# A change to a kernel

A Trainium2 kernel in Tile. Each change is traced through the code before it is run; then its result is given, and at the end why.

## The inputs

From the reference program:

~~~python
D_MODEL = 1024
BATCH = 1
SEQ = 512
DEPTH = 1
RET_HEADS = 8
RET_DK = 128
RET_DV = 256
RET_CHUNK = 128
ROPE_BASE = 10000.0
CONV_CH = D_MODEL
CONV_WIDTH = 31
D_FF = 2816
LN_EPS = 1e-5
QK_W = RET_HEADS * RET_DK
V_W = RET_HEADS * RET_DV
SPLIT_POINTS = tuple(int(p) for p in np.cumsum([QK_W, QK_W, V_W, V_W, CONV_CH, CONV_CH, D_MODEL]))
IN_W = 2 * QK_W + 2 * V_W + 2 * CONV_CH + 2 * D_MODEL
_first_inputs = first_inputs
_narrow_inputs = first_inputs
A_HEADS = 4
A_DK = 128
A_DV = 128
A_CHUNK = 64
A_W = A_HEADS * A_DK
A_V = A_HEADS * A_DV
B_HEADS = 8
B_GROUPS = 2
B_HD = 64
B_Q = B_HEADS * B_HD
B_KV = B_GROUPS * B_HD
CMP_LEN = 32
CMP_STRIDE = 16
CMP_HIDDEN = 256
SEL_LEN = 64
SEL_TOP = 16
N_LOCAL = 2
WINDOW = 512
Q_BLOCK = 128
C_HEADS = 8
C_HD = 64
C_W = C_HEADS * C_HD
C_DECAY_LORA = 64
C_AAA_LORA = 64
C_GATE_LORA = 128
LNX_EPS = 64e-5
REL_BUCKETS = 32
REL_MAX_DIST = 128
D_FF_2 = -(-8 * D_MODEL // (3 * 256)) * 256
N_BRANCH = 3
BRANCH_W = 512
def setup_inputs(seed=0):
    out = dict(first_inputs(seed))
    for name, value in second_inputs(seed + 1).items():
        if name != "x":
            out[name + "_2"] = value
    for name, value in third_inputs(seed + 2).items():
        if name != "x":
            out[name + "_3"] = value
    return out
def setup_inputs(seed=0):
    import zlib
    import numpy as np
    out = dict(_drawn_inputs(seed))
    spreads = {}
    factors = {}
    for name, (base, spread) in spreads.items():
        noise = np.random.default_rng([zlib.crc32(name.encode()), seed]).standard_normal(out[name].shape)
        drawn = base * np.exp(spread * noise) if base else spread * noise
        out[name] = __import__('jax').numpy.asarray(drawn.astype(out[name].dtype))
    for name, factor in factors.items():
        out[name] = (out[name] * factor).astype(out[name].dtype)
    return out
~~~

## The kernel

This version passes the check below. Parts that the changes do not touch are left out, as marked.

~~~python
import math
from contextlib import ExitStack
import numpy as np
import concourse.bass as bass
import concourse.tile as tile
from concourse import mybir
F32 = mybir.dt.float32
F32R = mybir.dt.float32r
U8 = mybir.dt.uint8
AF = mybir.ActivationFunctionType
ALU = mybir.AluOpType
AX = mybir.AxisListType.X
PSUM = bass.MemoryType.PSUM
T = 512
# ... lines 15 to 17 left out
TK = [slice(c * 128, c * 128 + 128) for c in range(4)]
class Net:
    def __init__(self, ctx, tc, A, nblk=76):
        self.tc, self.nc, self.A = tc, tc.nc, A
        nc = self.nc
        self.cp = ctx.enter_context(tc.tile_pool(name="cp", bufs=1))
        self.bp = ctx.enter_context(tc.tile_pool(name="bp", bufs=nblk))
        self.wp = ctx.enter_context(tc.tile_pool(name="wp", bufs=3))
        self.sp = ctx.enter_context(tc.tile_pool(name="sp", bufs=4))
        self.pp = ctx.enter_context(tc.tile_pool(name="pp", bufs=1, space=PSUM))
        self.dp = ctx.enter_context(tc.tile_pool(name="dp", bufs=1, space=bass.MemoryType.DRAM))
        self.ones = self.cp.tile([128, 128], F32, name="ones")
# ... lines 30 to 32 left out
        t = self.cp.tile([128, 192], F32, name="ident")
        nc.sync.dma_start(out=t, in_=A["ident"])
        self.ident, self.eye = t[:, :128], t[:, 128:]
        self.vecs = self.cp.tile([128, A["vecs"].shape[1]], F32, name="vecs")
        nc.sync.dma_start(out=self.vecs, in_=A["vecs"])
        self.done = set()
# ... lines 39 to 68 stand in the diff
        self.banks -= n
# ... lines 70 to 72 left out
    def blk(self, name="b", dt=F32, shape=None):
        return self.bp.tile(shape or [128, 512], dt, tag="B", name=name)
    def small(self, shape, name, bufs=4, dt=F32):
        return self.sp.tile(shape, dt, tag=name, name=name, bufs=bufs)
    def mm_ps(self, name="mm"):
        return self.pp.tile([128, 512], F32, tag="mm", name=name, bufs=3)
    def sm_ps(self, name="sm"):
        return self.pp.tile([128, 512], F32, tag="sm", name=name, bufs=4)
    def pair_ps(self, name):
        ps = self.mm_ps if self.banks >= 2 else self.sm_ps
# ... lines 83 to 88 stand in the diff
        self.nc.scalar.copy(hi, src)
        self.nc.vector.tensor_tensor(lo, src, hi, op=ALU.subtract)
        return hi, lo
    def split_scaled(self, src, scale, name="s"):
# ... lines 93 to 95 left out
        self.nc.vector.scalar_tensor_tensor(lo, src, scale, hi.bitcast(F32), op0=ALU.mult, op1=ALU.subtract)
        return hi, lo
    def wpiece(self, src):
        nc = self.nc
        n = src.shape[1]
        raw = self.wp.tile([128, n], F32, tag="wr", name="wr")
        nc.sync.dma_start(out=raw, in_=src)
        hi = self.wp.tile([128, n], F32R, tag="wh", name="wh")
        lo = self.wp.tile([128, n], F32R, tag="wl", name="wl")
        nc.scalar.copy(hi, raw)
        self.pieces += 1
        e = nc.gpsimd if self.pool_lo and self.pieces % self.pool_lo == 0 else nc.vector
        e.tensor_tensor(lo, raw, hi, op=ALU.subtract)
        return hi, lo
    def mm3(self, out, a, b, start, stop):
        mm = self.nc.tensor.matmul
        mm(out, a[0], b[0], start=start, stop=False)
        mm(out, a[0], b[1], start=False, stop=False)
        mm(out, a[1], b[0], start=False, stop=stop)
# ... lines 115 to 121 stand in the diff
        outs = [self.mm_ps() if i < 2 else self.sm_ps() for i in range(len(waps))]
        pieces = {}
        def step(i, k):
            if k % 8 == 0:
                pieces[i] = self.wpiece(waps[i][:, k * 128:min(K, k + 8) * 128])
            w, s = pieces[i], slice((k % 8) * 128, (k % 8) * 128 + 128)
            self.mm3(outs[i], (w[0][:, s], w[1][:, s]), xs[k], k == 0, k == K - 1)
        if outer:
# ... lines 130 to 142 stand in the diff
        yield from self.take(3)
        outs = [self.mm_ps() if i < 3 else self.sm_ps() for i in range(4)]
        K, n = len(xs), wap.shape[2] // 2
        for k in range(K):
            if k % 2 == 0:
                h, l = self.wpiece(wap[k // 2])
            s = slice((k % 2) * n, (k % 2) * n + n)
# ... lines 150 to 169 stand in the diff
        r = self.small([128, src.shape[1]], "rp")
        self.nc.gpsimd.tensor_tensor(r, src, self.mhalf[:, :src.shape[1]], op=ALU.pow)
# ... lines 172 to 174 left out
    def layer_norm_add(self, m, x):
# ... lines 176 to 193 left out
        if m < 4:
            total("S", x, 0)
            if m == 3:
# ... lines 197 to 199 left out
                bc = self.tok_bcast(mc)
# ... lines 201 to 209 left out
    def layer_norm_out(self, eps, g, b, func=None, split=True):
        nc, L = self.nc, self.ln
        st = self.tok_stat([L["Sd"], L["Q"]])
# ... lines 213 to 220 left out
        R = self.tok_bcast(r, "R")
        M = self.tok_bcast(mr, "M")
# ... lines 223 to 240 left out
        st = self.tok_stat([self.Q if Q is None else Q])
# ... lines 242 to 245 left out
        st = self.tok_stat([Q])
# ... lines 247 to 251 left out
    def rms_out(self, x, eps, w, sh=None):
        nc = self.nc
        R = self.rms_end(eps)
# ... lines 255 to 267 left out
    def rms_final(self, x, eps, w):
        R = self.rms_end(eps)
# ... lines 270 to 275 left out
    def ffn(self, h, gate, up, down, nf, scale, resid):
        nc = self.nc
        hid, sgs = [], {}
        def done(i, up_, ps):
            if not up_:
                sgs[i] = self.blk("sg")
                nc.scalar.activation(sgs[i], ps, AF.Silu)
            else:
                hd = self.blk("hd")
                nc.vector.scalar_tensor_tensor(hd, ps, scale, sgs.pop(i), op0=ALU.mult, op1=ALU.mult)
                hid.append(self.split(hd, "hid"))
        todo = [(j, u) for j in range(nf) for u in (0, 1)]
        while todo:
            g = todo[:1 if hid or sgs else 3]
            del todo[:len(g)]
            ps = yield from self.fm([(up if u else gate)[i] for i, u in g], h, len(g) > 1)
            for (i, u), p in zip(g, ps):
                done(i, u, p)
        for m in range(8):
            ps = yield from self.fm([down[m]], hid)
            resid(m, ps[0])
    def to_fm(self, y, nb, name="yf"):
# ... lines 298 to 304 stand in the diff
        for m in range(8):
# ... lines 306 to 309 left out
    def resid_ln(self, h):
        nc = self.nc
        self.layer_norm_begin()
        def resid(m, ps):
            t = self.blk("t")
            nc.vector.scalar_tensor_tensor(t, h[m][1].bitcast(F32), ALPHA, ps, op0=ALU.mult, op1=ALU.add)
            nc.vector.scalar_tensor_tensor(t, h[m][0].bitcast(F32), ALPHA, t, op0=ALU.mult, op1=ALU.add)
            self.layer_norm_add(m, t)
        return resid
    def bias1(self, m, r=slice(0, 128)):
        return self.vec("b_in_fm", m)[r]
    def mix1_products(self, h, M):
        nc, A = self.nc, self.A
        v_ = nc.vector
# ... lines 324 to 327 left out
        wf = A["w_in_fm"]
# ... lines 329 to 335 left out
        for hd in range(8):
            if hd % 2 == 0:
# ... lines 338 to 351 left out
                vv = []
# ... lines 353 to 365 left out
            for e in range(2):
                sg = M["g", hd, e] = self.blk("sg")
# ... lines 368 to 402 left out
        merged = []
# ... lines 404 to 410 left out
    def mix1_retention(self, M):
        nc, A = self.nc, self.A
        v_ = nc.vector
        for hd in range(8):
# ... lines 415 to 418 left out
            q, k, vv = M.pop(("q", hd)), M.pop(("k", hd)), M["v", hd // 2]
            P = []
            for c in range(4):
                n = T - 128 * c
                sc = self.sm_ps("sc")
# ... lines 424 to 446 left out
            R = yield from self.rms_row(1e-5, 256, qq[0])
# ... lines 448 to 453 left out
    def mix1_conv(self, M, nd=21):
        nc = self.nc
        v_ = nc.vector
        self.layer_norm_begin()
        for hd in range(8):
            yield f"u{hd}"
            u = M.pop(("u", hd))
            tap = lambda j: self.vec("conv_k", 31 * hd + j)
            acc, acc2 = self.blk("acc"), self.blk("acc2")
            v_.tensor_scalar(acc, u[:, :T], tap(0), self.vec("conv_b", hd), op0=ALU.mult, op1=ALU.add)
            nc.scalar.mul(acc2, u[:, nd:nd + T], tap(nd))
            j2 = nd + 1
            for j in range(1, nd):
                v_.scalar_tensor_tensor(acc, u[:, j:j + T], tap(j), acc, op0=ALU.mult, op1=ALU.add)
                if j % 2 == 1 and j2 < 31:
                    t = self.blk("ct")
                    nc.scalar.mul(t, u[:, j2:j2 + T], tap(j2))
                    nc.gpsimd.tensor_tensor(acc2, acc2, t, op=ALU.add)
                    j2 += 1
                if j % 2 == 0:
                    yield 2.6
            assert j2 == 31
            v_.tensor_tensor(acc, acc, acc2, op=ALU.add)
            self.layer_norm_add(hd, acc)
            yield 1.0
        yield 5.0
        M["conv"] = self.layer_norm_out(1e-5, "conv_ln_g", "conv_ln_b", AF.Silu)
        self.mark("conv")
    def out_proj(self, w, xs, resid):
        for m in range(8):
            ps = yield from self.fm([w[m]], xs)
            resid(m, ps[0])
# ... lines 486 to 500 stand in the diff
    def side2(self):
        nc, A = self.nc, self.A
        v_ = nc.vector
# ... lines 504 to 509 left out
        cs = self.cp.tile([128, 8], F32, name="cs")
        nc.scalar.activation(cs, self.vec("c_2", 0, 8), AF.Silu)
        self.ada = self.cp.tile([128, 48], F32, name="ada")
        for g in range(12):
            acc = self.blk("aa")
            for k in range(8):
                w = self.blk("aw")
                nc.sync.dma_start(out=w, in_=A["ada_w"][g, k])
                if k == 0:
                    v_.tensor_scalar(acc, w, cs[:, 0:1], None, op0=ALU.mult)
                else:
                    v_.scalar_tensor_tensor(acc, w, cs[:, k:k + 1], acc, op0=ALU.mult, op1=ALU.add)
# ... lines 522 to 528 stand in the diff
        self.n2 = self.cp.tile([128, 8], F32, name="n2")
        v_.scalar_tensor_tensor(self.n2, self.ada[:, 32:40], 1.0, self.vec("norm2", 0, 8), op0=ALU.add, op1=ALU.mult)
# ... lines 531 to 534 left out
    def toeplitz(self, table, onehot, n, name, masked):
        nc, A = self.nc, self.A
        rows = 33 if masked else 32
        tb = self.small([rows, 8], "tb", 1)
        if masked:
            nc.vector.memset(tb[32:33], -1e30)
        nc.sync.dma_start(out=tb[:32], in_=A[table])
        d = self.dp.tile([8, 128, n], F32, name=name)
        for i in range(0, n, 512):
            w = min(512, n - i)
            v = self.blk("tv")
# ... lines 546 to 570 stand in the diff
            m = self.blk("mask", U8, [128, 4, 512])
            for l in range(4):
# ... lines 573 to 585 stand in the diff
            f, na, lf, k = self.blk("f"), self.blk("na"), self.blk("lf"), self.blk("k")
            nc.scalar.copy(f, ps[1])
            v_.scalar_tensor_tensor(na, f, -1.0, f, op0=ALU.mult, op1=ALU.min)
            nc.scalar.activation(na, na, AF.Exp)
            nc.scalar.activation(na, na, AF.Ln, bias=1.0)
# ... lines 591 to 607 stand in the diff
                    mm(pe[:, TK[c]], lhsT=lh[:, TK[c]], rhs=mats[l], start=True, stop=False)
                    mm(pe[:, TK[c]], lhsT=ll[:, TK[c]], rhs=mats[l], start=False, stop=True)
# ... lines 610 to 632 left out
            ei, es = e, level(8)
# ... lines 634 to 653 left out
            for t in range(4):
                src = [(0, a0[:, TK[t - 1]])] if t > 0 else []
# ... lines 656 to 662 left out
            sq, ob = self.blk("sq"), self.blk("ob")
            nc.scalar.square(sq, o)
            nc.scalar.mul(ob, o, self.vec("hgrn_norm_w", hd))
            yield 1.0
            R = yield from self.rms_row(1e-5, 128, sq)
# ... lines 668 to 674 stand in the diff
        nc.gpsimd.memset(pad[:, :1], 0.0)
        nc.scalar.copy(pad[:, 1:T + 1], ps)
        o = self.blk("sh")
# ... lines 678 to 687 stand in the diff
        nc.sync.dma_start(out=g2, in_=A["rw_g2"])
        nc.sync.dma_start(out=w0, in_=A["rw_w0"].partition_broadcast(128))
        t = self.blk("lv")
        lv = self.blk("lv8", U8, [128, 2, 6, 64])
        for i in range(2):
            nc.sync.dma_start(out=t[:, :384], in_=A["rw_levels"][:, 384 * i:384 * i + 384])
            nc.gpsimd.tensor_copy(lv[:, i].rearrange("p l t -> p (l t)"), t[:, :384])
        ps = yield from self.fm([wf[self.CWA], wf[self.CG]], h, True)
        wa = self.token_shift(ps[0], 12)
# ... lines 697 to 702 stand in the diff
            mm(p, lhsT=wa[:64, TK[c]], rhs=lora[:64], start=True, stop=True)
            t = self.blk("sg")
            v_.tensor_tensor(t, p, w0, op=ALU.add)
# ... lines 706 to 727 stand in the diff
        a = self.blk("a")
# ... lines 729 to 733 left out
        mm(p, lhsT=g2[:, col], rhs=gs, start=True, stop=True)
# ... lines 735 to 737 left out
        st = self.sm_ps("st")
# ... lines 739 to 745 left out
        pb, pa, pt = self.sm_ps("pb"), self.sm_ps("pa"), self.sm_ps("pt")
# ... lines 747 to 756 left out
        sc = self.small([128, 8], "sc", 2)
# ... lines 758 to 760 left out
        bc = self.sm_ps("bc")
        for c in range(4):
            mm(bc[:, TK[c]], lhsT=rx[:, TK[c]], rhs=self.ident, start=True, stop=True)
        v_.tensor_tensor(kk, kk, bc, op=ALU.mult)
        ka = self.blk("ka")
        nc.gpsimd.tensor_scalar(ka, a, -1.0, self.vec("rw_k_a", b), op0=ALU.add, op1=ALU.mult)
        v_.scalar_tensor_tensor(k, ka, 1.0, k, op0=ALU.add, op1=ALU.mult)
# ... lines 768 to 770 left out
        mm(p, lhsT=self.hones, rhs=bo, start=True, stop=True)
        bv = self.blk("bv")
        v_.tensor_tensor(bv, v, p, op=ALU.mult)
        yield 2.0
        p = self.sm_ps("vt")
# ... lines 776 to 782 left out
        v_.tensor_tensor(rho, c8(r), c8(e1), op=ALU.mult)
        v_.tensor_tensor(alp, c8(kk), c8(e0), op=ALU.mult)
        ak = self.blk("ak")
        v_.scalar_tensor_tensor(ak, a, -1.0, kk, op0=ALU.mult, op1=ALU.mult)
        KB = []
# ... lines 788 to 796 left out
        ps = [self.sm_ps("P") for _ in range(2)]
# ... lines 798 to 800 left out
        for w in range(2):
            v_.tensor_tensor(NLT[H2[w]], c8(ps[w])[H2[1 - w]], mask[1][H2[1 - w]], op=ALU.mult)
            v_.tensor_tensor(KA[H2[w]], c8(ps[w])[H2[w]], mask[1][H2[w]], op=ALU.mult)
        yield 3.0
        KT = []
# ... lines 806 to 812 stand in the diff
        yield 1.0
        ps = [self.sm_ps("P") for _ in range(2)]
        for c, w in both:
            mm(ps[w][:, 64 * c:64 * c + 64], lhsT=KB[c][H2[w]], rhs=rho[H2[w], c], start=True, stop=True)
        P = [c8(self.blk("P")) for _ in range(2)]
# ... lines 818 to 833 left out
        at = kept(halves(alp, unit, "at"), "at")
# ... lines 835 to 845 left out
        for l in range(4, -1, -1):
            Z = kept(halves(NL, at_(W), "z"), "Z")
# ... lines 848 to 850 left out
            if l:
                yield 1.0
                pt = halves(Z, at_(Tm), "xt")
# ... lines 854 to 869 left out
        p = c8(self.sm_ps("pm"))
        for c, w in both[2:14]:
            u = H2[1 - w]
            mm(p[H2[w], c], lhsT=G[u, c], rhs=KT[c][w][u], start=True, stop=True)
# ... lines 874 to 880 stand in the diff
            v_.scalar_tensor_tensor(S[:, c + 1], p[:, c], sc[:, c:c + 1], S[:, c + 1], op0=ALU.mult, op1=ALU.add)
            yield 1.0
        p = c8(self.sm_ps("pu"))
        for c, w in both[2:]:
            mm(p[H2[1 - w], c], lhsT=GT[H2[w], c], rhs=S[H2[w], c], start=True, stop=True)
# ... lines 886 to 889 left out
        py = [self.sm_ps("py")[:, :256].rearrange("p (n e) -> p n e", n=4) for _ in range(2)]
# ... lines 891 to 897 left out
        sm = self.small([128, 4, 2], "sm8", 2)
# ... lines 899 to 907 left out
        v_.tensor_reduce(s2, c8(sq), axis=AX, op=ALU.add)
        v_.tensor_scalar(s2, s2, 1.0 / 64, 64e-5, op0=ALU.mult, op1=ALU.add)
        rs = self.rpow(s2)
        v_.tensor_tensor(c8(y), c8(y), rs.unsqueeze(2).to_broadcast([128, 8, 64]), op=ALU.mult)
# ... lines 912 to 928 stand in the diff
            t = self.blk("gate")
            self.nc.scalar.activation(t, ps[0], AF.Sigmoid)
            self.nc.sync.dma_start(out=out[i], in_=t)
    def compress(self, ps, pe, w1):
        nc, A = self.nc, self.A
# ... lines 934 to 936 left out
        xv = [t[:, :496].rearrange("p (j g n) -> p j g n", j=8, g=2) for t in xp]
        for g in range(2):
            x2 = self.blk("x2")
# ... lines 940 to 943 left out
            for jj in range(2):
                nc.vector.tensor_tensor(xv[jj][:, :, g], v[:, :, jj:jj + 31],
                                        peb[:, 8 * jj:8 * jj + 8].unsqueeze(2).to_broadcast([128, 8, 31]), op=ALU.add)
        p = [self.sm_ps("ch"), self.sm_ps("ch")]
        for j in range(16):
            if j % 2 == 0:
                w = self.blk("w1")
# ... lines 951 to 967 stand in the diff
        ps = yield from self.fm([wf[self.BVC]], h)
# ... lines 969 to 971 left out
        kc = self.small([128, 32], "kc", 1)
        p, p2 = self.sm_ps("kc"), self.sm_ps("vc")
        vd = self.blk("vd").rearrange("p (g c e) -> p g c e", g=2, c=4)
# ... lines 975 to 987 left out
        q, ks, vv = [], [], []
# ... lines 989 to 991 left out
        for m in (self.BKS, self.BKW):
            ps = yield from self.fm([wf[m]], h)
            ks.append(self.split(ps[0], "ks"))
        ps = yield from self.tm(A["w2_vg"], h)
        for p in ps:
            t = self.blk("vv")
# ... lines 998 to 1003 stand in the diff
                for g in range(2):
                    self.toeplitz_rows(st["R"][g], self.bias2, i + 4 * g, 640, 512)
            sm, R = st["sm"], st["R"]
# ... lines 1007 to 1010 left out
            es = []
# ... lines 1012 to 1023 left out
            pts, ets = [], []
            for g in range(2):
                if c < 2 and g:
                    pts.append(pts[0][:, n:])
# ... lines 1028 to 1034 stand in the diff
                ets = [t, t[:, n:]]
            else:
                for g in range(2):
                    t = self.blk("et")
                    (nc.scalar.copy if g else v_.tensor_copy)(t[:, :n], pts[g][:, :n])
# ... lines 1040 to 1055 left out
        def compressed(i, R, sm):
            sc = self.small([128, 2, 4, 32], "cs", 2)
            nc.gpsimd.memset(sc, -1e30)
            ps = [self.sm_ps("cs") for _ in range(2)]
# ... lines 1060 to 1072 left out
            v_.tensor_tensor(sc, sc, mx.unsqueeze(3).to_broadcast([128, 2, 4, 32]), op=ALU.subtract)
            nc.scalar.activation(sc, sc, AF.Exp)
            v_.tensor_reduce(sm[:, 0].rearrange("p c g -> p g c"), sc, axis=AX, op=ALU.add)
            v_.tensor_scalar(sm[:, 0], sm[:, 0], 1e-30, None, op0=ALU.max)
# ... lines 1077 to 1083 stand in the diff
            for g in range(2):
                mm(o[:, g], lhsT=ct[:, TK[g]], rhs=vd[:, g], start=True, stop=True)
            t = self.blk("ao")
            nc.scalar.copy(t.rearrange("p (c g e) -> p g c e", c=4, g=2), o)
            return t
        def final(i, sm, acc):
# ... lines 1090 to 1094 left out
            for br in range(3):
                w = sm[:, br].rearrange("p c g -> p (c g)").unsqueeze(2).to_broadcast([128, 8, 64])
                v_.tensor_tensor(v8(acc[br]), v8(acc[br]), w, op=ALU.mult)
            nc.gpsimd.tensor_tensor(acc[0], acc[0], acc[1], op=ALU.add)
            nc.gpsimd.tensor_tensor(acc[0], acc[0], acc[2], op=ALU.add)
            for _ in range(2):
# ... lines 1101 to 1107 stand in the diff
                st = {}
# ... lines 1109 to 1112 left out
    def resid_into(self, src, out, dst, scale):
        nc = self.nc
        def resid(m, ps):
            t = self.blk("xr")
            nc.sync.dma_start(out=t, in_=src[m])
            if scale is None:
                nc.vector.tensor_tensor(t, t, ps, op=ALU.add)
            else:
                nc.vector.scalar_tensor_tensor(t, ps, scale(m), t, op0=ALU.mult, op1=ALU.add)
            self.rms_add(t)
            if dst is not None:
                nc.sync.dma_start(out=dst[m], in_=t)
            out.append(t)
        return resid
    def merge2(self, i, y, gates, merged, waits=()):
        nc = self.nc
        for w in waits:
            yield w
        xs = []
        if isinstance(y, list):
            xs = y
        else:
            for m in range(4):
                t = self.blk("y")
                nc.sync.dma_start(out=t, in_=y[m])
                xs.append(self.split(t, "y"))
        for m in range(8):
            t = self.blk("gate")
            nc.sync.dma_start(out=t, in_=gates[8 * i + m])
            ps = yield from self.fm([self.A["w_branch"][i, m]], xs)
            nc.vector.tensor_tensor(t, t, ps[0], op=ALU.mult)
            if m in merged:
                nc.gpsimd.tensor_tensor(merged[m], merged[m], t, op=ALU.add)
            else:
                merged[m] = t
    def marked(self, gen, name):
        yield from gen
        self.mark(name)
    def run2(self, x):
        nc, A = self.nc, self.A
        scratch = lambda n, name: self.dp.tile([n, 128, T], F32, name=name)
        xd, xd2, gd, yc, ya = (scratch(n, s) for n, s in ((8, "xd2"), (8, "xd3"), (24, "gd"), (4, "ycd"), (4, "yad")))
        self.rms_begin()
        for m in range(8):
            self.rms_add(x[m])
# ... lines 1158 to 1191 stand in the diff
        v_ = nc.vector
        lq = self.small([32, 4], "lq", 1)
# ... lines 1194 to 1200 stand in the diff
        v_.tensor_tensor(nlam, le[:, 1:], le[:, :1], op=ALU.subtract)
        init = 0.8 - 0.6 * math.exp(0.0)
        v_.tensor_scalar(nlam, nlam, -init, None, op0=ALU.add)
        rows = N["rows"] = self.blk("rows")
        nc.sync.dma_start(out=rows[:, :192], in_=A["rows3"].partition_broadcast(128))
# ... lines 1206 to 1210 left out
        wf = A["w3_fm"]
# ... lines 1212 to 1218 left out
            v_.tensor_tensor(t, t, u, op=ALU.add)
# ... lines 1220 to 1226 stand in the diff
            N["qa", b], N["ka", b] = self.split_scaled(ps[0], 32 ** -0.5, "qa"), self.split(ps[1], "ka")
            self.mark(f"qa{b}")
        ps = yield from self.tm(A["w3_kv"], h)
        vb = N["vb"] = []
# ... lines 1231 to 1239 left out
        ps = yield from self.tm(A["w3_qb"], h)
# ... lines 1241 to 1248 left out
        ps = yield from self.tm(A["w3_va"], h)
# ... lines 1250 to 1262 left out
    def head_rms(self, dst, src, n, eps=1e-6):
# ... lines 1264 to 1270 left out
        nc.vector.tensor_tensor(dst, src, r.unsqueeze(2).to_broadcast([128, n, 64]), op=ALU.mult)
# ... lines 1272 to 1290 stand in the diff
            live.append(u)
            for g in list(reversed(live)):
                r = yield from self.one(g)
                if r:
                    live.remove(g)
# ... lines 1296 to 1308 left out
    def diff_attention(self, N, out):
        nc = self.nc
        v_ = nc.vector
        v8 = lambda t: t.rearrange("p (n e) -> p n e", n=8)
        def unit(b, c, e, st):
            yield f"qa{b}"
            R = self.blk("R3")
# ... lines 1316 to 1320 left out
            es = []
# ... lines 1322 to 1332 left out
            et = self.turned_rows(es[0])
# ... lines 1334 to 1347 left out
                nc.gpsimd.tensor_tensor(v8(o), v8(o), N["rows"][:, :64].unsqueeze(1).to_broadcast([128, 8, 64]),
                                        op=ALU.mult)
# ... lines 1350 to 1360 left out
    def gqa_attention(self, N, out):
        nc = self.nc
        v_ = nc.vector
        yield "gqa"
        def unit(i, c, st):
            ps = self.pair_ps("s")
            es = []
# ... lines 1368 to 1399 left out
    def run3(self, x, out):
        nc, A = self.nc, self.A
        xd = [self.dp.tile([8, 128, T], F32, name=f"xd{i}") for i in (4, 5, 6)]
        self.rms_begin()
        for m in range(8):
            self.rms_add(x[m])
            nc.sync.dma_start(out=xd[0][m], in_=x[m])
        w = lambda n: (lambda m: self.vec(n, m))
# ... lines 1408 to 1415 stand in the diff
            yield "ob"
            for m in range(8):
                t = self.blk("part")
                nc.sync.dma_start(out=t, in_=xd[1][m])
# ... lines 1420 to 1440 stand in the diff
        x = self.run1(self.side2())
        x = self.run2(x)
        self.run3(x, out)
def pack_fm(w):
    k, n = w.shape
# ... lines 1446 to 1470 left out
def shape_consts():
    C = {"ident": np.concatenate([np.eye(128), np.tile(np.eye(64), (2, 1))], axis=1)}
# ... lines 1473 to 1481 left out
    M = np.zeros((128, 9, 128))
# ... lines 1483 to 1506 left out
    oh = np.zeros((33, 640))
# ... lines 1508 to 1512 left out
    oh = np.zeros((32, 1024))
# ... lines 1514 to 1522 left out
    cs = np.repeat(np.cos(ang), 2, axis=1)
# ... lines 1524 to 1601 left out
~~~

## The check

Each version is built for the chip and then run in the instruction-level simulator with its race detector on. The run must end, and the outputs must be finite and agree with the reference within bounds. A version can fail by a data race, a semaphore race, a deadlock, NaN or inf, wrong values, a read of memory that it has not written, or a refusal by the build. The simulator fills memory that was never written with NaN and refuses most reads of bytes that still belong to an earlier tile. Tile gives a tile its slot at its first write; tiles of one tag take their slots in the order in which the code first writes them, while other ready work may be reordered; a deadlock over slots is found when the kernel is built. The race detector takes semaphore waits and drains, with what follows from them, as order. Queue order serves between TensorE's matmuls and transposes, except in the row-tile case below; on another engine it does not order a compute instruction's write after an earlier compute instruction's read, whatever the distance. It also counts as data races, when nothing orders them, two engines on one PSUM bank and 32-partition quadrant, reads included; two matmuls from different row tiles of one tiling mode into one bank and quadrant; and two Pool instructions in which different Q7 cores both read or both write the same 16 partitions, the cores being counted from each operand's start partition. A wait on an engine's compute instruction covers its earlier compute instructions. Most reads of SBUF or PSUM bytes last written under another tensor's name are refused, padding included.

## Change 1, to the kernel above

~~~diff
--- before.py
+++ after.py
@@ -39,30 +39,35 @@
         self.banks = 3
         self.pool_lo = 0
         self.pieces = 0
+        self.cost = 0.0
     def mark(self, *names):
         self.done.update(names)
-    def run(self, *streams):
-        now = 0.0
-        live = [[s[1], s[0], None] if isinstance(s, tuple) else [0.0, s, None] for s in streams]
+    def run(self, chains, fillers=()):
+        clock = 0.0
+        live = [[0.0, g, None, i < len(chains)] for i, g in enumerate([*chains, *fillers])]
         while live:
-            ready = []
+            able = []
             for s in live:
                 if s[2] is not None and (s[2] in self.done if isinstance(s[2], str) else s[2] <= self.banks):
-                    s[2], s[0] = None, max(s[0], now)
+                    s[2], s[0] = None, max(s[0], clock)
                 if s[2] is None:
-                    ready.append(s)
-            assert ready, [s[2] for s in live]
-            s = min(ready, key=lambda s: s[0])
-            now = max(now, s[0])
+                    able.append(s)
+            assert able, [s[2] for s in live]
+            ready = [s for s in able if s[0] <= clock]
+            s = min((s for s in ready if s[3]), key=lambda s: s[0], default=None) or (
+                ready[0] if ready else min(able, key=lambda s: s[0]))
+            start = clock = max(clock, s[0])
+            self.cost = 0.0
             try:
                 r = next(s[1])
             except StopIteration:
                 live.remove(s)
-                continue
-            if isinstance(r, (str, int)):
+                r = 0.0
+            clock += self.cost
+            if isinstance(r, float):
+                s[0] = max(clock, start + r)
+            else:
                 s[2] = r
-            else:
-                s[0] += r
     def take(self, n):
         while self.banks < n:
             yield n
@@ -83,6 +88,17 @@
         return [ps(name) for _ in range(2)]
     def ch_ps(self, name="ch"):
         return self.pp.tile([128, 512], F32, tag="ch", name=name, bufs=1)
+    def mm(self, out, lhsT, rhs, start=True, stop=True):
+        n = math.prod(rhs.shape[1:])
+        if rhs.dtype == F32R:
+            c = n / 2400
+        else:
+            c = n / 600 + max(0.02, 0.13 - n / 1200)
+        self.cost += c * (0.75 if lhsT.shape[0] <= 64 else 1.0)
+        self.nc.tensor.matmul(out, lhsT, rhs, start=start, stop=stop)
+    def turn(self, out, src):
+        self.cost += 0.11
+        self.nc.tensor.transpose(out, src, self.ident)
     def split(self, src, name="s"):
         hi = self.blk(name + "h", F32R)
         lo = self.blk(name + "l", F32R)
@@ -115,7 +131,7 @@
     def mm3s(self, outs, a, b):
         for i, (x, y) in enumerate(((0, 0), (0, 1), (1, 0))):
             for o, p, q in zip(outs, a, b):
-                self.nc.tensor.matmul(o, p[x], q[y], start=i == 0, stop=i == 2)
+                self.mm(o, p[x], q[y], start=i == 0, stop=i == 2)
     def fm(self, waps, xs, outer=False):
         K, n = len(xs), min(len(waps), 2)
         yield from self.take(n)
@@ -130,13 +146,13 @@
             for k in range(K):
                 for i in range(len(waps)):
                     step(i, k)
-                yield 0.65 * len(waps)
+                yield 0.0
         else:
             for i in range(len(waps)):
                 for k in range(K):
                     step(i, k)
                     if k % 2 == 1 or k == K - 1:
-                        yield 1.3
+                        yield 0.0
         self.banks += n
         return outs
     def tm(self, wap, xs):
@@ -150,20 +166,20 @@
             for c in range(4):
                 self.mm3(outs[c][:, :n], (xs[k][0][:, TK[c]], xs[k][1][:, TK[c]]), (h[:, s], l[:, s]),
                          k == 0, k == K - 1)
-            yield 2.6 * n / 512
+            yield 0.0
         self.banks += 3
         return outs
     def tok_stat(self, accs):
         st = self.sm_ps("st")
         for a, acc in enumerate(accs):
             for c in range(4):
-                self.nc.tensor.matmul(st[:, a * 4 + c:a * 4 + c + 1], lhsT=acc[:, TK[c]],
+                self.mm(st[:, a * 4 + c:a * 4 + c + 1], lhsT=acc[:, TK[c]],
                                       rhs=self.ones[:, 0:1], start=True, stop=True)
         return st
     def tok_bcast(self, col, name="bc"):
         bc = self.sm_ps(name)
         for c in range(4):
-            self.nc.tensor.matmul(bc[:, TK[c]], lhsT=col[:, c:c + 1].to_broadcast([128, 128]),
+            self.mm(bc[:, TK[c]], lhsT=col[:, c:c + 1].to_broadcast([128, 128]),
                                   rhs=self.ident, start=True, stop=True)
         return bc
     def rpow(self, src):
@@ -298,7 +314,7 @@
         for f in range(nb):
             p = self.sm_ps("fm")
             for c in range(4):
-                self.nc.tensor.transpose(p[:, TK[c]], y[c][:, TK[f]], self.ident)
+                self.turn(p[:, TK[c]], y[c][:, TK[f]])
             yield p
     def load_x(self):
         h = []
@@ -486,15 +502,15 @@
     def run1(self, side):
         A = self.A
         h = self.load_x()
-        self.run(self.ffn(h, A["ffn1_w_gate"], A["ffn1_w_up"], A["ffn1_w_down"], 22, 0.5, self.resid_ln(h)), side)
+        self.run([side], [self.ffn(h, A["ffn1_w_gate"], A["ffn1_w_up"], A["ffn1_w_down"], 22, 0.5, self.resid_ln(h))])
         h = self.layer_norm_out(1e-5, "ln1_g", "ln1_b")
         M = {}
         self.pool_lo = 3
-        self.run(self.mix1_products(h, M), self.mix1_retention(M), self.mix1_conv(M))
+        self.run([self.mix1_retention(M), self.mix1_conv(M)], [self.mix1_products(h, M)])
         self.pool_lo = 0
-        self.run(self.out_proj(A["w_out"], M["out"], self.resid_ln(h)))
+        self.run([self.out_proj(A["w_out"], M["out"], self.resid_ln(h))])
         h = self.layer_norm_out(1e-5, "ln2_g", "ln2_b")
-        self.run(self.ffn(h, A["ffn2_w_gate"], A["ffn2_w_up"], A["ffn2_w_down"], 22, 0.5, self.resid_ln(h)))
+        self.run([self.ffn(h, A["ffn2_w_gate"], A["ffn2_w_up"], A["ffn2_w_down"], 22, 0.5, self.resid_ln(h))])
         return self.layer_norm_out(1e-5, "ln3_g", "ln3_b", split=False)
     AQ, AF_, AG, BQ, BKC, BVC, BKS, BKW = 0, 4, 8, 12, 16, 17, 18, 19
     CR, CK, CV, CWA, CG, GATES = 20, 24, 28, 32, 33, 34
@@ -522,7 +538,7 @@
                 yield 2.6
             ps = self.ch_ps("ada")
             for j in range(4):
-                nc.tensor.matmul(ps[:, j:j + 1], lhsT=acc[:, TK[j]], rhs=self.ones[:, 0:1], start=True, stop=True)
+                self.mm(ps[:, j:j + 1], lhsT=acc[:, TK[j]], rhs=self.ones[:, 0:1], start=True, stop=True)
             v_.tensor_tensor(self.ada[:, 4 * g:4 * g + 4], ps[:, :4], self.vec("ada_b", 4 * g, 4), op=ALU.add)
         self.n1 = self.cp.tile([128, 8], F32, name="n1")
         v_.scalar_tensor_tensor(self.n1, self.ada[:, 8:16], 1.0, self.vec("norm1", 0, 8), op0=ALU.add, op1=ALU.mult)
@@ -546,25 +562,24 @@
             oh = self.blk("oh")
             nc.sync.dma_start(out=oh[:rows, :w], in_=A[onehot][:, i:i + w])
             ps = self.ch_ps("tp")
-            nc.tensor.matmul(ps[:8, :w], lhsT=tb, rhs=oh[:rows, :w], start=True, stop=True)
+            self.mm(ps[:8, :w], lhsT=tb, rhs=oh[:rows, :w], start=True, stop=True)
             nc.vector.tensor_copy(v[:8, :w], ps[:8, :w])
             nc.sync.dma_start(out=d[:, :, i:i + w], in_=v[:8, :w].unsqueeze(1).to_broadcast([8, 128, w]))
         return d
     def toeplitz_rows(self, dst, d, hd, n, w, at=0):
         base = d[hd]
         self.nc.sync.dma_start(out=dst, in_=bass.AP(base.tensor, base.offset + 127 + at, [[n - 1, 128], [1, w]]))
-    def hgrn(self, h, out):
+    def hgrn_products(self, h, H):
         nc, A = self.nc, self.A
         v_ = nc.vector
-        mm = nc.tensor.matmul
         wf = A["w2_fm"]
-        mats = []
+        mats = H["mats"] = []
         for i in range(3):
             t, m = self.blk("hm"), self.blk("mats", F32R)
             nc.sync.dma_start(out=t[:, :384], in_=A["hgrn_mats"][:, 384 * i:384 * i + 384])
             nc.scalar.copy(m[:, :384], t[:, :384])
             mats += [m[:, 128 * j:128 * j + 128] for j in range(3)]
-        masks = []
+        masks = H["masks"] = []
         for i in range(2):
             t = self.blk("hm")
             nc.sync.dma_start(out=t, in_=A["hgrn_mask"][:, 512 * i:512 * i + 512])
@@ -573,13 +588,9 @@
                 nc.gpsimd.tensor_copy(m[:, l].rearrange("p (c t) -> p c t", c=4),
                                       t[:, TK[l]].unsqueeze(1).to_broadcast([128, 4, 128]))
                 masks.append(m[:, l])
-        ps = yield from self.tm(A["w2_i"], h)
-        vt = []
-        for c in range(4):
-            t = self.blk("vt")
-            nc.scalar.copy(t, ps[c])
-            vt.append(t)
         for hd in range(4):
+            if hd > 1:
+                yield f"hgrn{hd - 1}"
             ps = yield from self.fm([wf[self.AQ + hd], wf[self.AF_ + hd]], h)
             q = self.blk("q")
             nc.scalar.activation(q, ps[0], AF.Silu)
@@ -591,17 +602,36 @@
             v_.scalar_tensor_tensor(lf, f, 0.0, na, op0=ALU.min, op1=ALU.subtract)
             v_.tensor_tensor(k, lf, f, op=ALU.subtract)
             nc.scalar.activation(k, k, AF.Exp)
+            yield 5.0
             pt = self.sm_ps("lt")
             for c in range(4):
-                nc.tensor.transpose(pt[:, TK[c]], lf[:, TK[c]], self.ident)
+                self.turn(pt[:, TK[c]], lf[:, TK[c]])
             lh, ll = self.blk("lh", F32R), self.blk("ll", F32R)
             nc.scalar.copy(lh, pt)
             v_.tensor_tensor(ll, pt, lh, op=ALU.subtract)
-            att = self.blk("att")
-            nc.gpsimd.memset(att, 0.0)
             ps = yield from self.fm([wf[self.AG + hd]], h)
             sg = self.blk("sg")
             nc.scalar.activation(sg, ps[0], AF.Sigmoid)
+            H[hd] = q, k, lh, ll, sg
+            if hd == 0:
+                ps = yield from self.tm(A["w2_i"], h)
+                vt = H["vt"] = []
+                for c in range(4):
+                    t = self.blk("vt")
+                    nc.scalar.copy(t, ps[c])
+                    vt.append(t)
+            self.mark(f"head{hd}")
+    def hgrn(self, H, out):
+        nc = self.nc
+        v_ = nc.vector
+        mm = self.mm
+        for hd in range(4):
+            yield f"head{hd}"
+            self.mark(f"hgrn{hd}")
+            mats, masks, vt = H["mats"], H["masks"], H["vt"]
+            q, k, lh, ll, sg = H.pop(hd)
+            att = self.blk("att")
+            nc.gpsimd.memset(att, 0.0)
             def level(l):
                 pe = self.sm_ps("pe")
                 for c in range(4):
@@ -668,7 +698,8 @@
             nc.gpsimd.tensor_tensor(ob, ob, sg, op=ALU.mult)
             v_.tensor_tensor(ob, ob, R, op=ALU.mult)
             nc.sync.dma_start(out=out[hd], in_=ob)
-            yield 1.0
+        H.clear()
+        yield 1.0
     def token_shift(self, ps, m):
         nc = self.nc
         pad = self.small([128, T + 30], "pad", 2)
@@ -678,10 +709,10 @@
         nc.vector.tensor_tensor(o, pad[:, :T], pad[:, 1:T + 1], op=ALU.subtract)
         nc.vector.scalar_tensor_tensor(o, o, self.vec("rw_mu", m), pad[:, 1:T + 1], op0=ALU.mult, op1=ALU.add)
         return o
-    def rwkv_begin(self, h, R):
+    def rwkv_products(self, h, R):
         nc, A = self.nc, self.A
         v_ = nc.vector
-        mm = nc.tensor.matmul
+        mm = self.mm
         wf = A["w2_fm"]
         lora, g2, w0 = self.blk("lora"), self.blk("g2"), self.blk("w0")
         nc.sync.dma_start(out=lora, in_=A["rw_lora"])
@@ -697,6 +728,8 @@
         gs = self.token_shift(ps[1], 13)
         nc.scalar.activation(wa[:64], wa[:64], AF.Tanh)
         nc.scalar.activation(gs, gs, AF.Sigmoid)
+        ps = yield from self.fm([wf[self.CR], wf[self.CK]], h)
+        R[0] = [self.token_shift(ps[0], 0), self.token_shift(ps[1], 4)]
         sg = []
         for c in range(4):
             p = self.sm_ps("w")
@@ -706,22 +739,27 @@
             nc.scalar.activation(t, t, AF.Sigmoid)
             sg.append(t)
         R.update(lora=lora, g2=g2, wa=wa, gs=gs, sg=sg, lv=lv)
-        self.mark("rw")
-    def rwkv_pair(self, h, R, b, out):
-        nc, A = self.nc, self.A
+        for b in range(4):
+            if b:
+                if b > 1:
+                    yield f"rwkv{b - 1}"
+                ps = yield from self.fm([wf[self.CR + b], wf[self.CK + b]], h)
+                R[b] = [self.token_shift(ps[0], b), self.token_shift(ps[1], 4 + b)]
+            ps = yield from self.fm([wf[self.CV + b]], h)
+            R[b].append(self.token_shift(ps[0], 8 + b))
+            self.mark(f"pair{b}")
+    def rwkv_pair(self, R, b, out):
+        nc = self.nc
         v_ = nc.vector
-        mm = nc.tensor.matmul
-        wf = A["w2_fm"]
+        mm = self.mm
         DK = math.exp(-0.5)
         col = TK[b]
-        yield "rw"
+        yield f"pair{b}"
+        self.mark(f"rwkv{b}")
         lora, g2, wa, gs, sg, lv = (R[n] for n in ("lora", "g2", "wa", "gs", "sg", "lv"))
         c8 = lambda t: t.rearrange("p (c t) -> p c t", c=8)
         both = [(c, w) for c in range(8) for w in range(2)]
-        ps = yield from self.fm([wf[self.CR + b], wf[self.CK + b]], h)
-        r, k = self.token_shift(ps[0], b), self.token_shift(ps[1], 4 + b)
-        ps = yield from self.fm([wf[self.CV + b]], h)
-        v = self.token_shift(ps[0], 8 + b)
+        r, k, v = R.pop(b)
         yield 1.0
         p = self.sm_ps("a")
         mm(p, lhsT=lora[64:, col], rhs=wa[64:], start=True, stop=True)
@@ -806,7 +844,7 @@
         for i in range(2):
             p = self.sm_ps("kt")
             for j in range(4):
-                nc.tensor.transpose(p[:, TK[j]], KB[4 * i + j], self.ident)
+                self.turn(p[:, TK[j]], KB[4 * i + j])
             t = self.blk("kt")
             nc.scalar.copy(t, p)
             KT += [[t[:, 128 * j + 64 * w:128 * j + 64 * w + 64] for w in range(2)] for j in range(4)]
@@ -874,7 +912,7 @@
         M = c8(self.blk("M"))
         v_.tensor_tensor(M[:, 1:7], p[:, 1:7], eyes[:, 1:7], op=ALU.add)
         yield 2.0
-        p = c8(self.ch_ps("pu"))
+        p = c8(self.sm_ps("pu"))
         for c in range(1, 7):
             for w in range(2):
                 mm(p[H2[w], c], lhsT=M[H2[w], c], rhs=S[H2[w], c], start=True, stop=True)
@@ -912,17 +950,17 @@
         yield 3.0
         p = self.sm_ps("yt")
         for c in range(4):
-            nc.tensor.transpose(p[:, TK[c]], y[:, TK[c]], self.ident)
+            self.turn(p[:, TK[c]], y[:, TK[c]])
         yT = self.blk("yT")
         nc.scalar.activation(yT, p, AF.Identity, scale=self.vec("rw_lnx_w", b), bias=self.vec("rw_lnx_b", b))
         nc.gpsimd.tensor_tensor(yT, yT, bv, op=ALU.add)
         nc.gpsimd.tensor_tensor(yT, yT, g, op=ALU.mult)
         nc.sync.dma_start(out=out[b], in_=yT)
         yield 3.0
-    def rwkv_pairs(self, h, R, bs, out):
-        for b in bs:
-            yield from self.rwkv_pair(h, R, b, out)
-            self.mark(f"pair{b}")
+    def rwkv(self, R, out):
+        for b in range(4):
+            yield from self.rwkv_pair(R, b, out)
+        R.clear()
     def spilled_gates(self, h, out):
         for i in range(24):
             ps = yield from self.fm([self.A["w2_fm"][self.GATES + i]], h)
@@ -951,17 +989,17 @@
                 nc.sync.dma_start(out=w, in_=A[w1][j // 2])
             for m in range(2):
                 o = (j % 2) * 256 + m * 128
-                nc.tensor.matmul(p[m][:, :62], lhsT=w[:, o:o + 128], rhs=xv[j // 8][:, j % 8].rearrange("p g n -> p (g n)"),
+                self.mm(p[m][:, :62], lhsT=w[:, o:o + 128], rhs=xv[j // 8][:, j % 8].rearrange("p g n -> p (g n)"),
                                  start=j == 0, stop=j == 15)
             yield 0.6
         ht = self.small([128, 2, 62], "ht", 2)
         for m in range(2):
             nc.scalar.activation(ht[:, m], p[m][:, :62], AF.Silu)
         return ht
-    def nsa(self, h, out):
+    def nsa_products(self, h, N):
         nc, A = self.nc, self.A
         v_ = nc.vector
-        mm = nc.tensor.matmul
+        mm = self.mm
         wf = A["w2_fm"]
         ps = yield from self.fm([wf[self.BKC]], h)
         htk = yield from self.compress(ps[0], "nsa_pe_k", "nsa_w1_k")
@@ -998,6 +1036,14 @@
             nc.scalar.copy(t[:, :256], p[:, :256])
             nc.scalar.activation(t[:, 256:280], p[:, 256:280], AF.Sigmoid)
             vv.append(t)
+        N.update(kc=kc, vd=vd, q=q, ks=ks, vv=vv)
+        self.mark("nsa")
+    def nsa(self, N, out):
+        nc = self.nc
+        v_ = nc.vector
+        mm = self.mm
+        yield "nsa"
+        kc, vd, q, ks, vv = (N[n] for n in ("kc", "vd", "q", "ks", "vv"))
         def unit(i, br, c, st):
             if (br, c) == (0, 0):
                 st.update(sm=self.small([128, 3, 4, 2], "sm", 2), R=[self.blk("R") for _ in range(2)])
@@ -1028,7 +1074,7 @@
                 else:
                     pts.append(self.sm_ps("pt"))
                 for s in range(k):
-                    nc.tensor.transpose(pts[g][:, TK[s]], es[g][:, TK[s]], self.ident)
+                    self.turn(pts[g][:, TK[s]], es[g][:, TK[s]])
             if c < 2:
                 t = self.blk("et")
                 nc.scalar.copy(t[:, :2 * n], pts[0][:, :2 * n])
@@ -1077,7 +1123,7 @@
             yield 2.0
             p = self.sm_ps("ct")
             for g in range(2):
-                nc.tensor.transpose(p[:, TK[g]], sc[:, g].rearrange("p c n -> p (c n)"), self.ident)
+                self.turn(p[:, TK[g]], sc[:, g].rearrange("p c n -> p (c n)"))
             ct = self.small([128, 256], "ct", 2)
             nc.scalar.copy(ct, p[:, :256])
             o = self.sm_ps("oc").rearrange("p (g c e) -> p g c e", g=2, c=4)
@@ -1101,7 +1147,7 @@
                 yield None
             p = self.sm_ps("fm")
             for c in range(4):
-                nc.tensor.transpose(p[:, TK[c]], acc[0][:, TK[c]], self.ident)
+                self.turn(p[:, TK[c]], acc[0][:, TK[c]])
             out.append(self.split(p, "yb"))
         def units():
             for i in range(4):
@@ -1158,34 +1204,33 @@
             nc.sync.dma_start(out=xd[m], in_=x[m])
         ada = lambda o: (lambda m: self.ada[:, o + m:o + m + 1])
         h = self.rms_out(x, 1e-6, lambda m: self.n1[:, m:m + 1], ada(0))
-        R, yb, merged = {}, [], {}
-        def hgrn():
-            yield "pair0"
-            yield from self.hgrn(h, ya)
+        R, H, N, yb, merged = {}, {}, {}, [], {}
+        def chain():
+            yield from self.hgrn(H, ya)
             self.mark("ya")
-        def nsa():
-            yield "pair2"
-            yield "pair3"
-            R.clear()
-            yield from self.nsa(h, yb)
+            yield from self.nsa(N, yb)
+        def products():
+            yield from self.hgrn_products(h, H)
+            yield "ya"
+            yield from self.nsa_products(h, N)
         def merge():
-            yield "pair2"
-            yield "pair3"
             yield "gates"
-            yield from self.merge2(2, yc, gd, merged)
             yield "ya"
             yield from self.merge2(0, ya, gd, merged)
-        self.run(self.rwkv_begin(h, R), self.rwkv_pairs(h, R, (0, 2), yc), self.rwkv_pairs(h, R, (1, 3), yc),
-                 (self.marked(self.spilled_gates(h, gd), "gates"), 15.0), hgrn(), nsa(), merge())
-        self.run(self.merge2(1, yb, gd, merged))
+            yield "yc"
+            yield from self.merge2(2, yc, gd, merged)
+        self.run([self.marked(self.rwkv(R, yc), "yc"), chain()],
+                 [self.rwkv_products(h, R), products(), merge(), self.marked(self.spilled_gates(h, gd), "gates")])
+        N.clear()
+        self.run([self.merge2(1, yb, gd, merged)])
         mg = [self.split(merged[m], "mg") for m in range(8)]
         x2 = []
         self.rms_begin()
-        self.run(self.out_proj(A["w_out_2"], mg, self.resid_into(xd, x2, xd2, ada(16))))
+        self.run([self.out_proj(A["w_out_2"], mg, self.resid_into(xd, x2, xd2, ada(16)))])
         h = self.rms_out(x2, 1e-6, lambda m: self.n2[:, m:m + 1], ada(24))
         x3 = []
         self.rms_begin()
-        self.run(self.ffn(h, A["ffn_w1_2"], A["ffn_w3_2"], A["ffn_w2_2"], 22, 1.0, self.resid_into(xd2, x3, None, ada(40))))
+        self.run([self.ffn(h, A["ffn_w1_2"], A["ffn_w3_2"], A["ffn_w2_2"], 22, 1.0, self.resid_into(xd2, x3, None, ada(40)))])
         return self.rms_final(x3, 1e-6, "final_norm_2")
     def mix3_products(self, h, N):
         nc, A = self.nc, self.A
@@ -1194,7 +1239,7 @@
         nc.sync.dma_start(out=lq, in_=A["lambdas"])
         v_.tensor_tensor(lq[:, :2], lq[:, :2], lq[:, 2:], op=ALU.mult)
         p = self.sm_ps("lam")
-        nc.tensor.matmul(p[:, :2], lhsT=self.ones[:32], rhs=lq[:, :2], start=True, stop=True)
+        self.mm(p[:, :2], lhsT=self.ones[:32], rhs=lq[:, :2], start=True, stop=True)
         le = self.small([128, 2], "le", 1)
         nc.scalar.activation(le, p[:, :2], AF.Exp)
         nlam = N["nlam"] = self.small([128, 1], "nl", 1)
@@ -1220,7 +1265,7 @@
         def fm_of(ts, f):
             p = self.sm_ps("fm")
             for c in range(4):
-                nc.tensor.transpose(p[:, TK[c]], ts[c][:, TK[f]], self.ident)
+                self.turn(p[:, TK[c]], ts[c][:, TK[f]])
             return self.split(p, "qf")
         def diff(b):
             ps = yield from self.fm([wf[b], wf[4 + b]], h)
@@ -1272,19 +1317,19 @@
     def turned(self, t, name):
         p = self.sm_ps("fm")
         for c in range(4):
-            self.nc.tensor.transpose(p[:, TK[c]], t[:, TK[c]], self.ident)
+            self.turn(p[:, TK[c]], t[:, TK[c]])
         return self.split(p, name)
     def turned_rows(self, e):
         nc = self.nc
         pt = self.sm_ps("pt")
         for s in range(4):
-            nc.tensor.transpose(pt[:, TK[s]], e[:, TK[s]], self.ident)
+            self.turn(pt[:, TK[s]], e[:, TK[s]])
         et = self.blk("et")
         nc.scalar.copy(et, pt)
         return et
     def pv(self, et, v, o):
         for s in range(4):
-            self.nc.tensor.matmul(o, lhsT=et[:, TK[s]], rhs=v(s), start=s == 0, stop=s == 3)
+            self.mm(o, lhsT=et[:, TK[s]], rhs=v(s), start=s == 0, stop=s == 3)
     def pipelined(self, units, t1, t2):
         live = []
         for u in units:
@@ -1408,8 +1453,8 @@
         h = self.rms_out(x, 1e-6, w("ffn1_norm_3"))
         x1 = []
         self.rms_begin()
-        self.run(self.ffn(h, A["ffn1_w_gate_3"], A["ffn1_w_up_3"], A["ffn1_w_down_3"], 22, 0.5,
-                          self.resid_into(xd[0], x1, xd[1], None)))
+        self.run([self.ffn(h, A["ffn1_w_gate_3"], A["ffn1_w_up_3"], A["ffn1_w_down_3"], 22, 0.5,
+                           self.resid_into(xd[0], x1, xd[1], None))])
         h = self.rms_out(x1, 1e-6, w("mix_norm_3"))
         N, oa, ob, part = {}, [], [], []
         def partial():
@@ -1420,21 +1465,21 @@
                 ps = yield from self.fm([A["w_out_3"][m][:, 512:]], ob)
                 nc.vector.tensor_tensor(t, t, ps[0], op=ALU.add)
                 part.append(t)
-        self.run(self.mix3_products(h, N), self.diff_attention(N, oa), self.gqa_attention(N, ob), partial())
+        self.run([self.diff_attention(N, oa), self.gqa_attention(N, ob)], [self.mix3_products(h, N), partial()])
         x2 = []
         self.rms_begin()
         for m in range(8):
             def last():
                 ps = yield from self.fm([A["w_out_3"][m][:, :512]], oa)
                 nc.vector.tensor_tensor(part[m], part[m], ps[0], op=ALU.add)
-            self.run(last())
+            self.run([last()])
             self.rms_add(part[m])
             nc.sync.dma_start(out=xd[2][m], in_=part[m])
         h = self.rms_out(part, 1e-6, w("ffn2_norm_3"))
         x3 = []
         self.rms_begin()
-        self.run(self.ffn(h, A["ffn2_w_gate_3"], A["ffn2_w_up_3"], A["ffn2_w_down_3"], 22, 0.5,
-                          self.resid_into(xd[2], x3, None, None)))
+        self.run([self.ffn(h, A["ffn2_w_gate_3"], A["ffn2_w_up_3"], A["ffn2_w_down_3"], 22, 0.5,
+                           self.resid_into(xd[2], x3, None, None))])
         for m, t in enumerate(self.rms_final(x3, 1e-6, "final_norm_3")):
             nc.sync.dma_start(out=out[m], in_=t)
     def run_all(self, out):
~~~

### Trace

1. The diff, in order.
 - `run`: the scheduler now takes `chains` and `fillers`. A clock advances by `self.cost`, and only a float yield is a time.
 - `mm`, `turn`: wrappers over TensorE matmul and transpose that add to the cost.
 - `mm3s`, `tok_stat`, `tok_bcast`, `to_fm`, `toeplitz`, `compress`, `turned`, `pv` and similar: the same instructions through the wrappers.
 - `fm`, `tm`: yield 0.0 instead of a fixed time.
 - `run1`: side streams and retention/conv become chains, products a filler.
 - `hgrn` split into `hgrn_products` and `hgrn` over a dict `H` (tag B tiles).
 - `rwkv_begin`/`rwkv_pair` become `rwkv_products` and `rwkv` over `R`; one pair at a time.
 - "pu": bank moves from tag ch (1 slot) to tag sm (4 slots).
 - `nsa` split over `N`; `run2` and `run3` rescheduled.

2. Does the new `run` stop or lose a stream? Each stream is `[time, gen, wait, is_chain]`. A waiting one becomes able when its mark is in `done` or `s[2] <= self.banks`. A ready chain goes first, else the first ready filler, else the earliest able stream. On `StopIteration` the stream is removed and `r = 0.0` is set on a list no longer used. Yields of str and int go to `s[2]`, floats to the clock. `take(n)` yields the int n. The printed time yields are all floats. The `yield None` in a unit goes through `one`, whose lines are left out and unchanged.

3. Marks in `run2`. `hgrn_products`: heads 0 and 1 run free; head 2 waits "hgrn1", head 3 "hgrn2". `hgrn` at head 1 waits "head1", then marks "hgrn1". Head 3's products need "hgrn2", marked when head 2 starts after "head2". No cycle. `vt` is set in the hd == 0 branch before "head0" is marked, so `H["vt"]` exists. For `rwkv_products`: `R[0]` gets r and k early, v is appended, "pair0" is marked; b = 1 runs on without a wait; b = 2 waits "rwkv1", b = 3 "rwkv2". `R.pop(b)` unpacks exactly r, k, v. `R.clear()` comes after pair 3, when products have nothing left to read. "ya", "nsa", "yc" and "gates" each have one producer that does not wait for its consumer: `products` waits "ya" after all hgrn heads, and the chain's `nsa` waits "nsa" after marking "ya". The assert should not fire.

4. Names after the split. `hgrn` uses `mats, masks, vt, q, k, lh, ll, sg`, all bound from `H`; `rwkv_pair` binds its shared tiles from `R`; `nsa` binds `kc, vd, q, ks, vv`. `A`, `wf` and `h` drop out of the consumers, and no printed line there uses them. Left-out lines cannot be checked. Tiles are passed as objects, so the writer and name are unchanged, and writes precede the marks.

5. Operands. `mm` forwards out, lhsT, rhs, start and stop unchanged; `math.prod(rhs.shape[1:])` also works for the 3-D `vd[:, g]`. `turn` passes `self.ident` as before. All outputs stay in PSUM, as the Trainium skill's page on PSUM requires of TensorE. GpSimd gains no PSUM operand: `token_shift` copies with ScalarE first.

6. mm tag, 3 slots, and the weight pool, 3 slots per tag. `fm` takes 1 or 2 banks, `tm` 3. Can four weight pieces be held across yields? In `run2` a two-output `fm` holds two pieces beside a one-output `fm` with one: three in all, matching banks 3. The three-output `fm` belongs to `ffn`, which runs beside `side2`, and `side2` takes no weights from this pool. `banks += n` happens before return, but each caller emits its reader without a yield in between. Closed by the `take` counts.

7. sm tag, 4 slots. `compress` holds two "ch" banks across sixteen `yield 0.6`. It formerly ran after pairs 2 and 3; now it starts after "ya" and may meet the rwkv chain. Does that leave rwkv short? Two remain. `P` uses two; `py` two; "pm", "pu", "vt", "bc" one at a time as printed. The stretch `pb, pa, pt` names three. A tile takes a slot at its first write, so pt can wait for pb's reader if that reader does not also need pt; the readers (lines 747 to 756) are left out. A reader needing all three would close a ring: "ch" needs later w1 blocks, and those come behind rwkv's blocks in tag B. That is possible, not shown.

8. Other sm holders at that time: `hgrn` is over, since "ya" precedes `nsa_products`; `tm` (w2_vg) follows `compress` in the same generator and holds one. Before, two rwkv pairs, hgrn and its `tm` could overlap on these four slots; now one pair with hgrn. Moving "pu" adds one bank: at that point "pm" has been read into M, so pu takes its place. Held over the S loop, it is one bank plus compress's two.

9. Tag B, 76 slots. First phase: h 16, rwkv shared tiles lora, g2, wa, gs, four sg and lv = 9, one pair plus the next r, k, v, mats 3, masks 2, vt 4, and two heads of 5. Formerly two whole pairs overlapped one hgrn head; one pair costs far more than 3 + 5 blocks, so this shrinks. Second phase: nsa holds vd 1, ks 4, vv 4 and the q splits, beside one pair. h dies once the products and `spilled_gates` end. `merge` adds xs 8 and merged up to 8, but it waits for "gates", the last filler, with 24 `fm` calls. Does the sum exceed 76? The pair's and units' full counts are left out, so the total cannot be formed; it is the tightest place.

10. Data order. `ob` and `yT` go to DRAM `ya`, `yc` and are read in `merge2` after the marks in code order, so Tile draws those dependencies. The `hgrn` attention memset moves next to its reader, still before it. `merged[m]` is first set by branch 0 and later added to; addition order changes only rounding. PSUM banks between engines are kept apart by Tile's tracking.

11. `run3` and `run1`: the same generators with another priority. `pair_ps` checks `banks >= 2` at its call, and its tiles' readers lie in unchanged code. `last()` is defined and run within each m, so the late binding is harmless.

12. Weighing: no certain fault follows from the printed lines. The riskiest new access is rwkv's three sm tiles beside compress's two held banks, with tag B under nsa, rwkv and merge next; slot-at-first-write eases the first and the `yield "gates"` the second. A slot deadlock at build is the main way this could fail; a pass is the likelier forecast.

Verdict before the run: it passes the check (chance of passing: 66 in 100).

### Result

The version deadlocked.

~~~text
DeadlockException: Deadlock detected!
Tile pad_3924 (needed by I-3925, InstMemset from kernel.py::390) is waiting for a slot of tag 'pad' (without tag= or offset=, a tile's tag is its name) of pool 'sp' (bufs=2); all of that tag's slots are held by pad_3320, pad_3544.
Tile cs_17900 (needed by I-17901, InstMemset from kernel.py::1104) is waiting for a slot of tag 'cs' (without tag= or offset=, a tile's tag is its name) of pool 'sp' (bufs=2); all of that tag's slots are held by cs_16571, cs_17216.
Tile pe_15756 (needed by I-15757, InstDMACopy from kernel.py::973) is waiting for a slot of tag 'pe' (without tag= or offset=, a tile's tag is its name) of pool 'sp' (bufs=1); all of that tag's slots are held by pe_15177.
Tile wh_4238 (needed by I-4240, InstTensorCopy from kernel.py::121) is waiting for a slot of tag 'wh' (without tag= or offset=, a tile's tag is its name) of pool 'wp' (bufs=3); all of that tag's slots are held by wh_4148, wh_4178, wh_4208.
Tile mm_4143 (needed by I-4155, InstMatmult from kernel.py::128) is waiting for a slot of tag 'mm' (without tag= or offset=, a tile's tag is its name) of pool 'pp' (bufs=3); all of that tag's slots are held by mm_3860, mm_4075, mm_4142.
Tile wr_4391 (needed by I-4392, InstDMACopy from kernel.py::118) is waiting for a slot of tag 'wr' (without tag= or offset=, a tile's tag is its name) of pool 'wp' (bufs=3); all of that tag's slots are held by wr_4236, wr_4309, wr_4339.
Tile sc_4777 (needed by I-4778, InstMatmult from kernel.py::128) is waiting for a slot of tag 'sm' of pool 'pp' (bufs=4); all of that tag's slots are held by sc_4737, sc_4747, sc_4762, sm_4145.
If the tiles on a line above must be live at the same time, raise bufs= for their tag or give some of them another tag.
  line 1643, in kernel: build(nc, arrays)
  line 1636, in build: with tile.TileContext(nc) as tc, ExitStack() as ctx:
~~~

## Trying a fix

The first line of the message has a third `pad` waiting at kernel.py::390 behind `pad_3320` and `pad_3544`, with `bufs=2`. By its place that write is likely in `mix1_products`, supplying `u` to `mix1_conv`. In the new `run` the clock moves under a ready filler only through `self.cost`, and `fm` and `tm` now yield 0.0. Their products go through `mm3`, which still has `mm = self.nc.tensor.matmul` and charges nothing. Once conv yields 2.6 it is not due, while the filler stays ready at the old clock and emits head after head before conv's last reads of the first pad. The `wh`, `wr`, `mm` and `sm` lines fit that stall. A repair can charge these matmuls; doing so in `mm3` covers both `fm` and `tm`.

~~~diff
--- before.py
+++ after.py
@@ -125,5 +125,5 @@
         return hi, lo
     def mm3(self, out, a, b, start, stop):
-        mm = self.nc.tensor.matmul
+        mm = self.mm
         mm(out, a[0], b[0], start=start, stop=False)
         mm(out, a[0], b[1], start=False, stop=False)
~~~

Three 512-column F32R matmuls then cost 0.64, close to the 0.65 that `fm` used to yield, so conv falls due again about every third filler step and should finish a pad before its slot is needed twice. Steps of 1.28 and 2.56 against 2.6 make conv lag a little, within one head of slack. The `sm` and tag B totals of `run2`, never reached by a sound schedule, remain the risk; a pass is likelier. Chance of passing: 75 in 100.

The patched version passed the check.

The pass bears out the unpriced `mm3` as the fault of the build; it does not show how far conv lags, and the patched version was not run on a chip. The patch cures the fault and adds no order: slots and instructions stay, only the order of emission changes. It gives up nothing of the change. The change moves those lines down by 16, so kernel.py::390 is line 374 of the kernel above, inside `mix1_products`; that its `pad` becomes the `u` of `mix1_conv` rests on lines left out. The printed code shows no second helper to mend.

## Why change 1 failed

Tile gives the slots of one tag in code order, as the check states, and `run` decides that order while it emits. A stream whose steps have no length is therefore written ahead of the readers that free its slots. Other ready work may be reordered, so that alone does not block conv's reads. They write blocks of tag "B" such as `acc` and `ct`, which likely wait their turn behind earlier blocks that wait in turn for the third `pad`; the message does not print that link. Before the change `yield 1.3`, `yield 0.65 * len(waps)` and `yield 2.6 * n / 512` gave every product step its length, whichever helper issued the matmuls.

On a chip. The build stops while the instructions are being ordered, so no program exists and nothing reaches a chip.

The trace in hindsight. Step 2 went wrong at "floats to the clock": a float sets only the stream's own `s[0]`, and a ready filler that yields 0.0 leaves the clock where it is unless `self.cost` grows. The step did not ask who adds to `self.cost`. Step 1 listed the wrappers' users and passed over `mm3`, whose body stands printed above `mm3s`. Setting `yield 0.0` beside that body shows a product step of zero length.

Step 11 dismissed `run1` as "the same generators with another priority". Priority decides emission order, and emission order decides slot order. The two-slot tag `pad` was never counted. Step 6 closed the `mm` tag by the `take` counts, but those cover readers that are emitted; a reader that itself waits for a slot keeps its bank, which is likely what the `mm` line shows.

Step 3 showed only that the marks have no cycle; that says nothing of slots. Steps 7 to 9 placed the risk in `run2`, between rwkv's three `sm` tiles and `compress`, and in the tag B total. The message lists no wait on tag B, and its `sm` line names `sc` at kernel.py::128, in `mm3`, which points to `mix1_retention` in `run1`. Its `cs` and `pe` lines name tiles of `nsa` and `compress`, in `run2`. Whether these only stand behind the stall in `run1` is not shown, since the patch prices the products of `run2` as well. The patched version passed with the slots of `run2` as the change left them.

To carry over. When a change replaces fixed yields by an accumulated cost to order emitted code, check that every step that no longer yields a time adds to that cost; a ready filler of zero cost can run ahead of the chain that frees its slots.
